# A change to a kernel

A Trainium2 kernel in raw Bass. Each change is traced through the code before it is run; then its result is given, and at the end why.

## The inputs

From the reference program:

~~~python
D_MODEL = 1024
BATCH = 1
SEQ = 512
DEPTH = 2
N_MIXERS = 4
F32 = jnp.float32
ROPE_THETA = 10000.0
DEEPNORM_ALPHA = (2.0 * DEPTH) ** 0.25
DEEPNORM_BETA = (8.0 * DEPTH) ** -0.25
LN_EPS = 1e-5
NEG_INF = -1e30
D_FF = ((8 * D_MODEL + 3 * 256 - 1) // (3 * 256)) * 256
RWKV_HEAD_DIM = 64
RWKV_HEADS = D_MODEL // RWKV_HEAD_DIM
RWKV_LORA_DECAY = 64
RWKV_LORA_ICLR = 64
RWKV_LORA_GATE = 128
RWKV_GN_EPS = 64e-5
GDN_HEAD_DIM = 128
GDN_HEADS = D_MODEL // GDN_HEAD_DIM
GDN_CONV = 4
GDN_CHUNK = 64
GDN_QKV = 3 * GDN_HEADS * GDN_HEAD_DIM
GDN_PROJ = 4 * GDN_HEADS * GDN_HEAD_DIM + 2 * GDN_HEADS
DIFF_HEADS = 8
DIFF_HEAD_DIM = D_MODEL // (2 * DIFF_HEADS)
ATTN_Q_BLOCK = 128
SWA_HEAD_DIM = 64
SWA_Q_HEADS = D_MODEL // SWA_HEAD_DIM
SWA_KV_HEADS = SWA_Q_HEADS // 8
SWA_WINDOW = 128
SWA_QKV = (SWA_Q_HEADS + 2 * SWA_KV_HEADS) * SWA_HEAD_DIM
N_MIXERS_2 = 2
SSD_D_INNER = 2 * D_MODEL
SSD_HEAD_DIM = 64
SSD_N_HEADS = SSD_D_INNER // SSD_HEAD_DIM
SSD_N_GROUPS = 4
def setup_inputs(seed=0):
    out = dict(first_inputs(seed))
    for name, value in second_inputs(seed + 1).items():
        if name != "x":
            out[name + "_2"] = value
    return out
def setup_inputs(seed=0):
    import zlib
    import numpy as np
    out = dict(_drawn_inputs(seed))
    spreads = {}
    factors = {'rwkv_w1': 5.496,
     'rwkv_w2': 5.271,
     'rwkv_a0': 3.896,
     'rwkv_gn_g': 6.497,
     'rwkv_gn_b': 7.539,
     'gdn_norm_g': 6.526,
     'ssd_conv_b_2': 3.652,
     'ssd_d_2': 8.0,
     'ssd_norm_w_2': 4.989,
     'moe_b_router_group_2': 8.0,
     'moe_b_router_expert_2': 8.0}
    for name, (base, spread) in spreads.items():
        noise = np.random.default_rng([zlib.crc32(name.encode()), seed]).standard_normal(out[name].shape)
        drawn = base * np.exp(spread * noise) if base else spread * noise
        out[name] = jnp.asarray(drawn.astype(out[name].dtype))
    for name, factor in factors.items():
        out[name] = (out[name] * factor).astype(out[name].dtype)
    return out
~~~

## The kernel

This version passes the check below. Parts that the changes do not touch are left out, as marked.

~~~python
import concourse.bass as bass
import numpy as np
from concourse import mybir
from concourse.alu_op_type import AluOpType as ALU
from contextlib import ExitStack
F32 = mybir.dt.float32
I32 = mybir.dt.int32
U32 = mybir.dt.uint32
ACT = mybir.ActivationFunctionType
AX = mybir.AxisListType
P = 128
T = 512
D = 1024
TT = T // P
DK = D // P
BANK = 512
LAYERS = 2
ALPHA = (2.0 * LAYERS) ** 0.25
# ... lines 19 to 32 left out
    def sb(self, name, shape, dt=F32):
        return self.stack.enter_context(self.nc.sbuf_tensor(f"{self.name}_{name}", shape, dt))
    def ps(self, name, shape, dt=F32):
        return self.stack.enter_context(self.nc.psum_tensor(f"{self.name}_{name}", shape, dt))
    def sem(self, name):
        s = self.stack.enter_context(self.nc.semaphore(f"{self.name}_{name}"))
        self.sems.append(s)
        return s
# ... lines 41 to 57 left out
        self.tile, self.sem, self.pieces, self.total = tile, sem, pieces, 0
# ... lines 59 to 67 left out
    def __init__(self, k, st, ring, shape, space=None):
# ... lines 69 to 81 left out
    def wait(self, eng, n):
        if n:
            eng.wait_ge(self.loaded[(n - 1) % self.count], 16 * ((n - 1) // self.count + 1))
        else:
            eng.wait_ge(self.ahead.sem, self.need)
# ... lines 87 to 93 left out
    def wait(self, eng, n):
        eng.wait_ge(self.loaded[n % self.count], 16 * (n // self.count + 1))
class Chain:
    def __init__(self, eng, sem, start=0):
        self.eng, self.sem, self.n = eng, sem, start
    def __call__(self, ins):
        self.n = self.n + 1
        ins.then_inc(self.sem, 1)
        self.eng.wait_ge(self.sem, self.n)
def accumulate(nc, out, pairs):
    for i, (lhsT, rhs) in enumerate(pairs):
        last = nc.tensor.matmul(out, lhsT, rhs, start=(i == 0), stop=(i == len(pairs) - 1))
    return last
def keep_busy(nc, k, out, n):
    for _ in range(n):
# ... lines 109 to 115 left out
    def __init__(self, nc, k, st, ada_w, ada_b, ga_dram, chunks, sums, per=4):
# ... lines 117 to 122 left out
        self.acc, self.bias, self.row = st.sb("ada_acc", [P, self.CW]), st.sb("ada_bias", [P, self.CW]), st.sb("ada_row", [1, self.CW])
# ... lines 124 to 202 left out
    ps = st.ps("ada_sums", [P, BANK])
# ... lines 204 to 391 left out
        V, g, b = self.nc.vector, self.k.cold[:, 0, self.at, :], self.k.cold[:, 1, self.at, :]
# ... lines 393 to 401 left out
    def vector_tile(self, step, tt, ys, ready=None, ps=None):
# ... lines 403 to 460 left out
        step = Chain(pool, self.pool_step)
        for tt in range(TT):
# ... lines 463 to 492 left out
        for tt in range(TT):
# ... lines 494 to 497 left out
def project_norm_stage(nc, k, name, h, n_k, w, ga_row, ln_g, ln_b, turn, out, at, ahead=True, follow=False):
    RING, PER = 4, 2
# ... lines 500 to 564 left out
            def _(dve):
                step = Chain(dve, dstep)
                norm.columns(step)
                dve.wait_ge(rows_in, 48 if ga is not None else 32)
                for tt in range(TT):
                    norm.vector_tile(step, tt, [y[:, tt, half, :] for half in range(2)],
                                     lambda half: dve.wait_ge(made, 2 * tt + half + 1), lambda q: y[:, q, :, :])
            @block.gpsimd
            def _(pool):
                pool.wait_ge(rows_in, 48 if ga is not None else 32)
                norm.pool(pool)
class Seven:
    BANKS, KH = 7, DK // 2
    P1, P5, P6, P7, P4 = range(5)
    def __init__(self, nc, k, st, name, width, fold=None):
        self.nc, self.k, self.width = nc, k, width
        self.fold = fold if fold is not None else (lambda ap: ap)
        self.ps = st.ps("seven", [P, self.BANKS, BANK])
# ... lines 583 to 636 left out
        V, f, u2, u3 = self.nc.vector, self.fold, self.u2[:, n % 2, :], self.u3[:, n % 2, :]
# ... lines 638 to 701 left out
    def row(self, m, i, j):
        return self.xr[:, j * self.KH:(j + 1) * self.KH, 2 * m + i, :]
# ... lines 704 to 706 left out
        V, s, x = self.nc.vector, self.s, self.x
# ... lines 708 to 730 left out
def ffn_stages(nc, k, l, w_in, w_out, ga_row, ln_g, ln_b, turn, out, ada_args):
    CW, RING = 256, 3
# ... lines 733 to 737 left out
            both, act_out = st.sb("both", [P, 2, 2, T]), st.sb("act_out", [P, 2, T])
# ... lines 739 to 741 left out
            silu_done, h_done = st.sem("silu_done"), st.sem("h_done")
# ... lines 743 to 755 left out
                def _(pool):
                    for n in range(len(pairs)):
                        ring.wait(pool, n)
                        seven.sums(pool, n, ring[n])
                    pool.wait_ge(seven.sums_done, 4 * len(pairs))
                @block.tensor
                def _(pe):
                    for n in range(len(pairs)):
                        if 2 <= n < adas + 2:
                            ada.tensor(pe, n - 2)
                        ring.wait(pe, n)
                        seven.products(pe, n, seven.operands(n, ring[n]))
# ... lines 768 to 810 left out
def inverse_stage(nc, k, name, lt, n_items):
    LEVELS = 7
    W = 4 * P
    with Stage(nc, name) as st:
# ... lines 815 to 818 left out
        tt_ = st.sb("tt", [P, 2, W])
        px, pz, pzt = st.ps("px", [P, 2, BANK]), st.ps("pz", [P, 2, BANK]), st.ps("pzt", [P, 2, BANK])
        src_in, masked, x_made, x_taken = st.sem("src_in"), st.sem("masked"), st.sem("x_made"), st.sem("x_taken")
        z_made, zt_made, t_joined, joined = st.sem("z_made"), st.sem("zt_made"), st.sem("t_joined"), st.sem("joined")
        N = n_items // 2
# ... lines 824 to 898 left out
def rwkv_stages(nc, k, p, x, ga_row, ln_g, ln_b, gn_g_row, gn_b_row, turn, out, ada_args):
    with Stage(nc, "rwkv") as outer:
# ... lines 901 to 906 left out
        with Stage(nc, "rwkv_proj") as st:
            CW, RING, BANKS = 256, 2, 5
# ... lines 909 to 921 left out
            ps = st.ps("ps", [P, BANKS, BANK])
# ... lines 923 to 944 left out
                def _(pool):
                    nc.gpsimd.memset(eps[:, :], 1e-6).then_inc(eps_in, 1)
                    for j in range(DK):
                        pool.wait_ge(exp_done, j + 1)
                        pool.wait_ge(prod_done, j + 1)
                        nc.gpsimd.tensor_tensor(kh[:, j, :], kh[:, j, :], cum[:, j, :], ALU.mult)
                        nc.gpsimd.tensor_tensor(ar[:, j, 1, :], ar[:, j, 1, :], er[:, j, :], ALU.mult).then_inc(scaled, 1)
# ... lines 952 to 1099 left out
        with Stage(nc, "rwkv_rec") as st:
            ITEMS, GR, LEVELS, HB = NC * 4, 4, 7, P // 2
            W = 4 * HB
            N, PHASES = ITEMS // 2, 7
# ... lines 1104 to 1118 left out
            px, pzt, ps = st.ps("px", [P, 2, BANK]), st.ps("pzt", [P, 2, BANK]), st.ps("ps", [P, 4, BANK])
            A, B, C_, D_ = range(4)
# ... lines 1121 to 1366 left out
                    def take_turned(c):
                        act.wait_ge(s["turn_made"], c + 1)
                        for half in range(2):
                            last = act.activation(bh[:, half * 4:half * 4 + 4, chunk(c)],
                                                  ps[:, A + half, :].rearrange("p (d t) -> p d t", d=4), ACT.Copy)
                        last.then_inc(s["turn_taken"], 1)
# ... lines 1373 to 1505 left out
                    def slot(i, q):
                        if i:
                            scan(*item(i, q))
                        elif q < 8:
                            mixes(q)
                        elif q < 12:
                            ada.part(dve, q - 8)
# ... lines 1513 to 1569 left out
        ps = st.ps("ps", [P, 4, BANK])
# ... lines 1571 to 1573 left out
            def _(pe):
                for n, (srcs, _) in enumerate(jobs):
                    if n >= 4:
                        pe.wait_ge((taken_a, taken_d)[n % 2], (n - 4) // 2 + 1)
                    for q in range(4):
                        last = nc.tensor.transpose(ps[:, n % 4, q * P:(q + 1) * P], srcs[q], k.ident[:, :])
                    last.then_inc(made, 1)
            @block.scalar
            def _(act):
                for n in range(0, len(jobs), 2):
                    act.wait_ge(made, n + 1)
                    act.activation(jobs[n][1], ps[:, n % 4, :].rearrange("p (a t) -> p a t", a=4), ACT.Copy).then_inc(taken_a, 1)
            @block.vector
            def _(dve):
                for n in range(1, len(jobs), 2):
                    dve.wait_ge(made, n + 1)
                    nc.vector.tensor_copy(jobs[n][1], ps[:, n % 4, :].rearrange("p (a t) -> p a t", a=4)).then_inc(taken_d, 1)
def gdn_stages(nc, k, a, ga_row, ln_g, ln_b, turn, out):
    H, HW = GDN_HEADS, P
    w_in = a["gdn_w_in"][0]
    with Stage(nc, "gdn") as outer:
# ... lines 1595 to 1599 left out
        with Stage(nc, "gdn_proj") as st:
            CW, RING, BANKS = 256, 2, 5
            w = [w_in[:, c * CW:(c + 1) * CW].rearrange("(k p) n -> p k n", p=P) for c in range(4 * D // CW)]
            small_w = w_in[:, 4 * D:4 * D + 2 * H]
            N_FEAT, GROUPS, UNITS = QKV_TILES, 2 * len(w), 2 * H
# ... lines 1605 to 1611 left out
            ps, norm = st.ps("ps", [P, BANKS, BANK]), st.ps("norm", [P, 2, BANK])
# ... lines 1613 to 1619 left out
            with nc.Block() as block:
# ... lines 1621 to 1633 left out
                def _(pool):
                    for n in range(UNITS):
                        pool.wait_ge(s["silu_done"], n + 1)
                        if n >= 2:
                            pool.wait_ge(s["norm_done"], n - 1)
                        nc.gpsimd.tensor_tensor(sq[:, n % 2, :], feat[:, n, :], feat[:, n, :], ALU.mult).then_inc(s["sq_done"], 1)
                @block.tensor
                def _(pe):
                    for g_ in range(GROUPS):
                        c = g_ // 2
                        if g_ >= BANKS:
                            before = g_ - BANKS
# ... lines 1646 to 1778 left out
        with Stage(nc, "gdn_rec") as st:
            ITEMS, LEVELS, HB, PHASES = NC * 2, 7, P // 2, 7
            N, W = ITEMS // 2, 4 * HB
            A, B, C_, D_ = range(4)
# ... lines 1783 to 1793 left out
            px, pzt, ps = st.ps("px", [P, 2, BANK]), st.ps("pzt", [P, 2, BANK]), st.ps("ps", [P, 4, 4, P])
# ... lines 1795 to 1806 left out
            with nc.Block() as block:
                @block.sync
                def _(sp):
                    sp.dma_start(gr[:, :], row_broadcast(a["gdn_norm_g"][0])).then_inc(s["row_in"], 16)
                    sp.wait_ge(s["row_in"], 16)
# ... lines 1812 to 1834 left out
                def _(pe):
# ... lines 1836 to 1897 left out
                    def slot(i, q):
# ... lines 1899 to 1957 left out
                def _(act):
# ... lines 1959 to 1961 left out
                    def take_turned(c):
                        act.wait_ge(s["turn_made"], c + 1)
                        for half in range(2):
                            last = act.activation(yt[:, half * 4:half * 4 + 4, chunk(c)], ps[:, A + half, :, :], ACT.Copy)
                        last.then_inc(s["turn_taken"], 1)
# ... lines 1967 to 1994 left out
                    def slot(i, q):
                        if i:
                            scan(*item(i, q))
                        elif q % PHASES == 1:
                            decay(2 + q // PHASES)
# ... lines 2000 to 2013 left out
                def _(dve):
# ... lines 2015 to 2047 left out
                    def gates(c):
# ... lines 2049 to 2087 left out
                    def slot(i, q):
                        if i:
                            scan(*item(i, q))
                        elif q % PHASES == 1:
                            arguments(2 + q // PHASES)
                        elif q % PHASES == 2:
                            take_low(2 + q // PHASES)
# ... lines 2095 to 2133 left out
SSD_HEADS, SSD_GROUPS, SSD_INNER = 32, 4, 2048
SSD_EPS = 1e-5
B_NORM_W = CONV * QKV_TILES
def ssd_stages(nc, k, a, ln_g, ln_b, turn, out):
    H, G, E, N, HP = SSD_HEADS, SSD_GROUPS, SSD_HEADS // SSD_GROUPS, P, 64
    GW = E * HP
    X_TILES, N_FEAT, TURNS = SSD_INNER // P, SSD_TILES, SSD_INNER // P + G
    w_in = a["ssd_w_in_2"][0]
    taps, bias = k.colc, k.colc[:, CONV * SSD_TILES:5 * SSD_TILES]
    with Stage(nc, "ssd") as outer:
        z = outer.sb("z", [P, TT, SSD_INNER])
        with Stage(nc, "ssd_mix") as mix:
            feat, xdt, bt = mix.sb("feat", [P, N_FEAT, T]), mix.sb("xdt", [P, TT, SSD_INNER]), mix.sb("bt", [P, TT, G * N])
            dt, da, cs, e_cs, e_rest, e_last = (mix.sb(n, [P, TT, H]) for n in ("dt", "da", "cs", "e_cs", "e_rest", "e_last"))
            with Stage(nc, "ssd_proj") as st:
                CW, RING, BANKS = 256, 2, 5
# ... lines 2150 to 2160 left out
                ps, turned = st.ps("ps", [P, BANKS, BANK]), st.ps("turned", [P, 2, BANK])
# ... lines 2162 to 2166 left out
                with nc.Block() as block:
# ... lines 2168 to 2182 left out
                    def _(pool):
                        pool.wait_ge(s["d_done"], 2)
                        for m in range(X_TILES):
                            pool.wait_ge(s["turn_made"], m + 1)
                            nc.gpsimd.tensor_tensor(feat[:, m, :], feat[:, m, :], d_col[:, m:m + 1].to_broadcast([P, T]), ALU.mult).then_inc(s["scaled"], 1)
                        pool.wait_ge(s["scaled"], X_TILES)
                    @block.tensor
                    def _(pe):
                        for g_ in range(GROUPS):
                            c = g_ // 2
                            if g_ >= BANKS:
                                before = g_ - BANKS
# ... lines 2195 to 2308 left out
            with Stage(nc, "ssd_scan") as st:
# ... lines 2310 to 2319 left out
                e2 = lambda ap: ap.rearrange("p (e n) -> p e n", e=E)
# ... lines 2321 to 2443 left out
                            nc.vector.tensor_tensor(yv[:, :], yv[:, :], y[:, b, :], ALU.add).then_inc(s["y_taken"], 1)
# ... lines 2445 to 2482 left out
                            nc.vector.tensor_tensor(m[:, b, :, :], dec[:, b, :, :], cb[:, g:g + 1, :].to_broadcast([P, E, P]), ALU.mult).then_inc(s["m_done"], 1)
# ... lines 2484 to 2489 left out
class Turned:
    def __init__(self, tile):
        self.tile = tile
    def __getitem__(self, key):
        _, kk, t = key
# ... lines 2495 to 2499 left out
NEG = -1e30
def attention_stages(nc, k, a, ln_g, ln_b, turn, out):
    R, G, H = STRIDE, ATT_GROUPS, ATT_HEADS
    HB = H * ATT_HD
    w_qkv = a["attn_w_qkv_2"][0]
    with Stage(nc, "att") as outer:
# ... lines 2506 to 2508 left out
        with Stage(nc, "att_tok") as tk:
            qk = tk.sb("qk", [P, R, G, 2, HB])
            cos, sin = tk.sb("cos", [P, R, ROPE_HALF]), tk.sb("sin", [P, R, ROPE_HALF])
            with Stage(nc, "att_proj") as st:
                RING, CB, CW = 2, 3 * G, SevenTokens.CW
# ... lines 2514 to 2521 left out
                pos_i, pos = st.sb("pos_i", [P, R], I32), st.sb("pos", [P, R])
# ... lines 2523 to 2550 left out
                    def _(pool):
                        for n in range(PIECES):
                            ring.wait(pool, n)
                            seven.sums(pool, n, ring[n])
                        pool.wait_ge(seven.sums_done, 4 * PIECES)
                    @block.tensor
                    def _(pe):
                        for n in range(PIECES):
                            ring.wait(pe, n)
                            if n == 0:
                                pe.wait_ge(seven.x_done, 2)
                            seven.products(pe, n, seven.operands(n, ring[n]))
# ... lines 2563 to 2625 left out
        with Stage(nc, "att_core") as st:
# ... lines 2627 to 2642 left out
            with nc.Block() as block:
                @block.gpsimd
                def _(pool):
# ... lines 2646 to 2648 left out
                    for base, sign in ((0, 1), (P, -1)):
                        step(nc.gpsimd.affine_select(out=m0[:, :, :, :], in_=m0[:, :, :, :], compare_op=ALU.is_ge, fill=NEG, base=base,
                                                     pattern=[[sign, R], [-sign, R], [-4 * sign, P]], channel_multiplier=4 * sign))
                    step(nc.gpsimd.memset(m12[:, 0, :], 0.0))
                    pool.wait_ge(s["bits_done"], 1)
                    for w in range(2):
                        step(nc.gpsimd.affine_select(out=m12[:, w, :], in_=m12[:, w, :], compare_op=ALU.is_ge, fill=NEG, base=0,
                                                     pattern=[[-1, P]], channel_multiplier=1))
# ... lines 2657 to 2700 left out
                def _(act):
# ... lines 2702 to 2707 left out
                    def take_turned(n):
                        b = n % 2
                        act.wait_ge(s["t_made"], n + 1)
                        if n >= 2:
                            act.wait_ge(s["o_made"], n - 1)
                        act.activation(pt[:, b, 0:4, :], pst[:, 0, :].rearrange("p (a t) -> p a t", a=4), ACT.Copy)
                        act.activation(pt[:, b, 4:6, :], pst[:, 1, 0:2 * P].rearrange("p (a t) -> p a t", a=2), ACT.Copy).then_inc(s["t_taken"], 1)
# ... lines 2715 to 2721 left out
                def _(dve):
# ... lines 2723 to 2729 left out
                    def first(n):
                        r, b, d = n // H, n % 2, n % DEEP
                        dve.wait_ge(s["s_made"], n + 1)
                        if n >= DEEP:
                            dve.wait_ge(s["exp_done"], n - DEEP + 1)
# ... lines 2735 to 2739 left out
                    def inverse_sum(n):
                        d = n % DEEP
                        dve.wait_ge(s["exp_done"], n + 1)
                        if n >= DEEP:
                            dve.wait_ge(s["norm_done"], n - DEEP + 1)
                        nc.vector.reciprocal(rl[:, d:d + 1], l[:, d:d + 1]).then_inc(s["inv_done"], 1)
# ... lines 2746 to 2761 left out
MOE_GROUPS, MOE_PER, MOE_EXPERTS, MOE_HIDDEN = 4, 8, 32, 512
SLOTS = 64
ASSIGN = 2 * T
FIRST = 32
MORE = ASSIGN // SLOTS
MAX_BLOCKS = FIRST + MORE
ROUNDS = T // SLOTS
def moe_stages(nc, k, a, l, turn, out):
    E, HID, HK = MOE_EXPERTS, MOE_HIDDEN, MOE_HIDDEN // P
    G, PER = MOE_GROUPS, MOE_PER
    HALF = D // 2
    y_rows = k.y_rows[l]
    with Stage(nc, f"moe{l}") as outer:
        gates = outer.sb("gates", [P, TT, 2])
        yf, yi = outer.sb("yf", [P, 2, TT]), outer.sb("yi", [P, TT, 2], U32)
        io, nblk, bend = (outer.sb(n, [P, E]) for n in ("io", "nblk", "bend"))
# ... lines 2778 to 2783 left out
        def slot(n):
            return n % 2, n // 2
        def gate_up(w, side):
            return wg[:, w, side, :, :]
        def down(w):
            return wd[:, w, :, :]
        halves = lambda w: w.rearrange("p (h k) n -> p h (k n)", h=2)
        def load_gate(sp, e, w):
            sp.dma_start(halves(gate_up(w, 0)), w_gate[:, e, :, :]).then_inc(gate_in[w], 16)
        def load_up(sp, e, w):
            sp.dma_start(halves(gate_up(w, 1)), w_up[:, e, :, :]).then_inc(up_in[w], 16)
# ... lines 2795 to 2801 stand in the diff
            mx, mi, tmp, m2 = (st.sb(n, [P, TT]) for n in ("mx", "mi", "tmp", "m2"))
            ohg, eg = st.sb("ohg", [P, TT, G]), st.sb("eg", [P, TT, G])
            es, e2, cand = (st.sb(n, [P, TT, PER]) for n in ("es", "e2", "cand"))
            oh = [st.sb(f"oh{j}", [P, TT, PER]) for j in range(2)]
            big = st.sb("big", [P, TT, G, PER])
            mj = st.sb("mj", [P, 2, TT, E])
            m = st.sb("m", [P, TT, E])
            cnt, bstart = st.sb("cnt", [P, E]), st.sb("bstart", [P, E])
            cmp_, limit = st.sb("cmp", [P, E, ROUNDS]), st.sb("limit", [P, ROUNDS])
            before, rank = st.sb("before", [P, TT, E]), st.sb("rank", [P, TT, E])
# ... lines 2812 to 2918 stand in the diff
            hs, h, ht = st.sb("hs", [P, 2, HH]), st.sb("h", [P, 2, HH]), st.sb("ht", [P, 2, HM, 2, SLOTS])
            wide, be = st.sb("wide", [P, MORE, E]), st.sb("be", [P, MORE])
# ... lines 2921 to 2929 stand in the diff
                return eng.value_load(info[0:1, B:B + 1], min_val=PAIRS, max_val=B // 2)
            with nc.Block() as block:
                @block.sync
                def _(sp):
                    def load(n, e, w, before):
                        sp.wait_ge(s["gate_made"], before + 1)
                        load_gate(sp, e, w)
                        sp.wait_ge(s["gu_made"], before + 1)
# ... lines 2938 to 2943 stand in the diff
                    with sp.Fori(LAST, end) as it:
                        for b in range(2):
                            n = 2 * it + b
                            e = sp.value_load(info[0:1, bass.ds(n, 1)], min_val=0, max_val=E - 1)
                            load(n, bass.ds(e, 1), slot(2 * LAST + b)[0], n - 2)
                @block.tensor
                def _(pe):
                    def gather(n, pair, b, q, part, first=False):
                        if part == 0:
                            pe.wait_ge(s["sel_done"], pair + 1)
                            if not first:
                                pe.wait_ge(s["xg_taken"], n)
# ... lines 2956 to 2959 left out
                        if part == 1:
                            last.then_inc(s["gathered"], 1)
                    def turn_rows(n, first=False):
                        pe.wait_ge(s["xg_taken"], n + 1)
                        if not first:
                            pe.wait_ge(s["xt_taken"], n)
                        for m in range(QUARTER):
                            last = nc.tensor.transpose(px[:, m, :], xg[:, m:HALF:QUARTER], k.ident[:, :])
                        last.then_inc(s["xt_made"], 1)
                    def one(n, b, w, use, ahead=None, first=False):
                        pe.wait_ge(s["xt_taken"], n + 1)
                        for side in range(2):
# ... lines 2972 to 2976 left out
                            last.then_inc(s[("gate_made", "gu_made")[side]], 1)
                        if ahead is not None:
                            gather(n + 1, *ahead, 0)
                        pe.wait_ge(s["h_done"], n + 1)
                        for m in range(HM):
                            last = nc.tensor.transpose(ph[:, m, :], h[:, b, m:HH:HM], k.ident[:, :])
                        last.then_inc(s["ht_made"], 1)
                        if ahead is not None:
                            gather(n + 1, *ahead, 1)
                        pe.wait_ge(s["ht_taken"], n + 1)
                        pe.wait_ge(down_in[w], 16 * use + 16)
                        if not first:
                            pe.wait_ge(s["y_taken"], n)
                        for kk in range(HK):
                            for half in range(2):
                                last = nc.tensor.matmul(py[half * SLOTS:(half + 1) * SLOTS, :], ht[:, b, kk % HM, kk // HM, :],
                                                        down(w)[:, kk, half * HALF:(half + 1) * HALF], start=(kk == 0), stop=(kk == HK - 1))
# ... lines 2994 to 2999 stand in the diff
                    for n in range(2 * LAST):
                        ahead = ((n + 1) // 2, (n + 1) % 2, (n + 1) // 2 % 2) if n + 1 < 2 * LAST else None
                        one(n, n % 2, *slot(n), ahead, n == 0)
                    end = pairs_end(pe)
                    with pe.Fori(LAST, end) as it:
                        for part in range(2):
                            gather(2 * it, it, 0, LAST % 2, part)
                        turn_rows(2 * it)
                        for b in range(2):
# ... lines 3009 to 3011 left out
                def _(act):
                    def one(n, b, use):
                        act.wait_ge(s["gate_made"], n + 1)
                        if use is not None:
                            act.wait_ge(s["h_done"], n - 1)
                        act.activation(hs[:, b, :], pg[:, b, 0, 0:HH], ACT.Silu).then_inc(s["silu_done"], 1)
                        act.wait_ge(s["y_made"], n + 1)
                        if use is not None:
                            act.wait_ge(stored[b], 32 * use)
                        act.activation(yb[:, b, :], py[:, :], ACT.Copy).then_inc(s["y_taken"], 1)
                        act.wait_ge(s["y_taken"], n + 1)
# ... lines 3023 to 3028 stand in the diff
                    end = pairs_end(act)
                    with act.Fori(LAST, end) as it:
                        for b in range(2):
# ... lines 3032 to 3037 stand in the diff
                    for b in range(2):
                        pool.wait_ge(stored[b], 32 * end)
                @block.vector
                def _(dve):
                    step = Chain(dve, s["dve_step"])
# ... lines 3043 to 3054 stand in the diff
                        dve.wait_ge(s["gathered"], n + 1)
                        if not first:
                            dve.wait_ge(s["xt_made"], n)
                        V.tensor_copy(xg[:, :], pxg[:, :]).then_inc(s["xg_taken"], 1)
                    def take_turned(n, b):
                        dve.wait_ge(s["xt_made"], n + 1)
                        V.tensor_copy(xt[:, b, :, :].rearrange("p (h m) s -> p m h s", h=2),
                                      px[:, :, :].rearrange("p m (h s) -> p m h s", h=2)).then_inc(s["xt_taken"], 1)
                    def one(n, b):
                        dve.wait_ge(s["silu_done"], n + 1)
                        dve.wait_ge(s["gu_made"], n + 1)
                        V.tensor_tensor(h[:, b, :], hs[:, b, :], pg[:, b, 1, 0:HH], ALU.mult).then_inc(s["h_done"], 1)
                        dve.wait_ge(s["ht_made"], n + 1)
                        V.tensor_copy(ht[:, b, :, :, :].rearrange("p m a s -> p m (a s)"), ph[:, :, :]).then_inc(s["ht_taken"], 1)
                    def blocks_beyond():
                        per_b = lambda ap: ap.rearrange("p (a e) -> p a e", a=1).to_broadcast([P, MORE, E])
                        per_e = lambda ap: ap.unsqueeze(2).to_broadcast([P, MORE, E])
                        step(V.tensor_tensor(wide[:, :, :], per_b(bend[:, :]), per_e(io[:, 0:MORE]), ALU.is_le))
                        step(V.tensor_reduce(be[:, :], wide[:, :, :], AX.X, ALU.add))
                        step(V.tensor_scalar(be[:, :], be[:, :], float(E - 1), None, ALU.min))
                        step(V.tensor_copy(info[:, 0:FIRST], io[:, :]))
                        step(V.tensor_copy(info[:, FIRST:B], be[:, :]))
                        step(V.tensor_tensor(odd[:, :], io[:, 0:MORE:2], bend[:, E - 1:E].to_broadcast([P, MORE // 2]), ALU.is_lt))
# ... lines 3078 to 3089 stand in the diff
                        if n + 1 < 2 * LAST:
                            take_rows(n + 1)
                            take_turned(n + 1, (n + 1) % 2)
                        if n % 2 == 0 and n // 2 + 2 < LAST:
                            select(n // 2 + 2, n // 2 % 2)
                    end = pairs_end(dve)
                    with dve.Fori(LAST, end) as it:
                        select(it, LAST % 2)
                        take_rows(2 * it)
# ... lines 3099 to 3104 left out
        with Stage(nc, f"merge{l}") as st:
# ... lines 3106 to 3112 left out
            rows_in, dstep = st.sem("rows_in"), st.sem("dve_step")
# ... lines 3114 to 3134 left out
                def _(pe):
                    for tt in range(TT if turn is not None else 0):
                        if tt >= 2:
                            pe.wait_ge(norm.taken_a, tt - 1)
                        norm.tensor_tile(pe, tt, ps[:, tt % 2, :, :])
# ... lines 3140 to 3181 left out
        sb = lambda name, shape, dt=F32: stack.enter_context(nc.sbuf_tensor(name, shape, dt))
# ... lines 3183 to 3185 left out
        k.ut = sb("ut", [P, DK, T + 1])
        k.ident, k.ones, k.per_head = sb("ident", [P, P]), sb("ones", [P, P]), sb("per_head", [P, P])
        k.causal, k.level = sb("causal", [P, 2, P]), sb("level", [P, 7, P])
# ... lines 3189 to 3208 left out
        k.router = Router(k, kept.sem("router_in"), a)
# ... lines 3210 to 3225 left out
class Router:
# ... lines 3227 to 3230 left out
        self.w, self.b, self.sem, self.a = tile[:, 0:DK, :], tile[:, DK, :], sem, a
    def load(self, sp, l):
        a, G = self.a, MOE_GROUPS
# ... lines 3234 to 3237 left out
    def wait(self, eng, l):
        eng.wait_ge(self.sem, self.COUNT * (l + 1))
# ... lines 3240 to 3257 left out
~~~

## The check

Each version is built for the chip and then run in the instruction-level simulator with its race detector on. The run must end, and the outputs must be finite and agree with the reference within bounds. A version can fail by a data race, a semaphore race, a deadlock, NaN or inf, wrong values, a read of memory that it has not written, or a refusal by the build. The simulator fills memory that was never written with NaN and refuses most reads of bytes that still belong to an earlier tile. The race detector takes semaphore waits and drains, with what follows from them, as order. Queue order serves between TensorE's matmuls and transposes, except in the row-tile case below; on another engine it does not order a compute instruction's write after an earlier compute instruction's read, whatever the distance. It also counts as data races, when nothing orders them, two engines on one PSUM bank and 32-partition quadrant, reads included; two matmuls from different row tiles of one tiling mode into one bank and quadrant; and two Pool instructions in which different Q7 cores both read or both write the same 16 partitions, the cores being counted from each operand's start partition. A wait on an engine's compute instruction covers its earlier compute instructions. Most reads of SBUF or PSUM bytes last written under another tensor's name are refused, padding included.

## Change 1, to the kernel above

~~~diff
--- before.py
+++ after.py
@@ -2795,7 +2795,14 @@
         def load_down(sp, e, w):
             sp.dma_start(halves(down(w)), w_down[:, e, :, :]).then_inc(down_in[w], 16)
         one_of = lambda e: slice(e, e + 1)
-        with Stage(nc, f"route{l}") as st:
+        with Stage(nc, f"experts{l}") as st:
+            HH = HID // 2
+            HM = HH // P
+            QUARTER = DK // 2
+            PAIRS = FIRST // 2
+            LAST = PAIRS - 1
+            B = MAX_BLOCKS
+            FAR = 2048
             wr, br = k.router.w, k.router.b
             iom = st.sb("iom", [P, PER])
             lg = st.sb("lg", [P, TT, G + E])
@@ -2812,107 +2819,9 @@
             pos, picked = st.sb("pos", [P, TT, E]), st.sb("picked", [P, 2, TT, E])
             late, early, place = st.sb("late", [P, TT, E]), st.sb("early", [P, E]), st.sb("place", [P, E])
             ew, gw = st.sb("ew", [P, TT]), st.sb("gw", [P, TT])
-            plg, prk, pct = st.ps("plg", [P, TT, G + E]), st.ps("prk", [P, TT, E]), st.ps("pct", [P, TT, E])
-            names = ("logits_made", "iota_done", "dve_step", "exp_asked", "exp_done", "m_done", "counted")
-            s = {n: st.sem(n) for n in names}
-            with nc.Block() as block:
-                @block.sync
-                def _(sp):
-                    for n in range(2):
-                        w, _ = slot(n)
-                        load_gate(sp, one_of(n), w)
-                        load_up(sp, one_of(n), w)
-                        load_down(sp, one_of(n), w)
-                @block.tensor
-                def _(pe):
-                    k.router.wait(pe, l)
-                    for tt in range(TT):
-                        last = accumulate(nc, plg[:, tt, :], [(k.ut[:, kk, 1 + tt * P:1 + (tt + 1) * P], wr[:, kk, :]) for kk in range(DK)])
-                    last.then_inc(s["logits_made"], 1)
-                    pe.wait_ge(s["m_done"], 1)
-                    nc.tensor.matmul(pct[:, :, :], k.ones[:, :], m[:, :, :], start=True, stop=True).then_inc(s["counted"], 1)
-                    nc.tensor.matmul(prk[:, :, :], k.causal[:, 0, :], m[:, :, :], start=True, stop=True).then_inc(s["counted"], 1)
-                @block.scalar
-                def _(act):
-                    act.wait_ge(s["exp_asked"], 1)
-                    act.activation(eg[:, :, :], eg[:, :, :], ACT.Exp).then_inc(s["exp_done"], 1)
-                    act.wait_ge(s["exp_asked"], 2)
-                    act.activation(ew[:, :], ew[:, :], ACT.Exp).then_inc(s["exp_done"], 1)
-                @block.gpsimd
-                def _(pool):
-                    nc.gpsimd.iota(io[:, :], pattern=[[1, E]], base=0, channel_multiplier=0, allow_small_or_imprecise_dtypes=True).then_inc(s["iota_done"], 1)
-                    nc.gpsimd.iota(iom[:, :], pattern=[[1, PER]], base=-64, channel_multiplier=0, allow_small_or_imprecise_dtypes=True).then_inc(s["iota_done"], 1)
-                @block.vector
-                def _(dve):
-                    step = Chain(dve, s["dve_step"])
-                    V = nc.vector
-                    dve.wait_ge(s["iota_done"], 2)
-                    step(V.tensor_scalar(limit[:, :], io[:, 0:ROUNDS], float(SLOTS), None, ALU.mult))
-                    step(V.tensor_scalar(early[:, :], io[:, :], float(SLOTS), None, ALU.mult))
-                    step(V.memset(before[:, 0, :], 0.0))
-                    k.router.wait(dve, l)
-                    dve.wait_ge(s["logits_made"], 1)
-                    bt = lambda ap, n: ap.unsqueeze(2).to_broadcast([P, TT, n])
-                    row = lambda ap, n: ap.rearrange("p (a n) -> p a n", a=1).to_broadcast([P, TT, n])
-                    step(V.tensor_tensor(lg[:, :, :], plg[:, :, :], row(br, G + E), ALU.add))
-                    def arg_max(vals, n, onehot, scratch, best):
-                        step(V.tensor_reduce(best, vals, AX.X, ALU.max))
-                        step(V.tensor_tensor(scratch, vals, bt(best, n), ALU.is_equal))
-                        step(V.tensor_tensor(scratch, scratch, row(iom[:, 0:n], n), ALU.mult))
-                        step(V.tensor_reduce(mi[:, :], scratch, AX.X, ALU.min))
-                        step(V.tensor_tensor(onehot, row(iom[:, 0:n], n), bt(mi[:, :], n), ALU.is_equal))
-                    gl = lg[:, :, 0:G]
-                    arg_max(gl, G, ohg[:, :, :], eg[:, :, :], mx[:, :])
-                    step(V.tensor_tensor(eg[:, :, :], gl, bt(mx[:, :], G), ALU.subtract))
-                    dve.sem_inc(s["exp_asked"], 1)
-                    le = lg[:, :, G:].rearrange("p t (g e) -> p t g e", g=G)
-                    in_group = ohg[:, :, :].unsqueeze(3).to_broadcast([P, TT, G, PER])
-                    step(V.tensor_tensor(big[:, :, :, :], le, in_group, ALU.mult))
-                    step(V.tensor_reduce(es[:, :, :], big[:, :, :, :].rearrange("p t g e -> p t e g"), AX.X, ALU.add))
-                    arg_max(es[:, :, :], PER, oh[0][:, :, :], cand[:, :, :], mx[:, :])
-                    step(V.scalar_tensor_tensor(e2[:, :, :], oh[0][:, :, :], NEG, es[:, :, :], ALU.mult, ALU.add))
-                    arg_max(e2[:, :, :], PER, oh[1][:, :, :], cand[:, :, :], m2[:, :])
-                    step(V.tensor_tensor(ew[:, :], m2[:, :], mx[:, :], ALU.subtract))
-                    dve.sem_inc(s["exp_asked"], 1)
-                    for j in range(2):
-                        step(V.tensor_tensor(mj[:, j, :, :].rearrange("p t (g e) -> p t g e", g=G), in_group,
-                                             oh[j][:, :, :].unsqueeze(2).to_broadcast([P, TT, G, PER]), ALU.mult))
-                    V.tensor_tensor(m[:, :, :], mj[:, 0, :, :], mj[:, 1, :, :], ALU.add).then_inc(s["m_done"], 1)
-                    dve.wait_ge(s["exp_done"], 2)
-                    step(V.tensor_reduce(gw[:, :], eg[:, :, :], AX.X, ALU.add))
-                    step(V.tensor_scalar(tmp[:, :], ew[:, :], 1.0, ALPHA, ALU.add, ALU.mult))
-                    step(V.tensor_tensor(gw[:, :], gw[:, :], tmp[:, :], ALU.mult))
-                    step(V.reciprocal(gates[:, :, 0], gw[:, :]))
-                    step(V.tensor_tensor(gates[:, :, 1], gates[:, :, 0], ew[:, :], ALU.mult))
-                    dve.wait_ge(s["counted"], 1)
-                    for tt in range(1, TT):
-                        step(V.tensor_tensor(before[:, tt, :], before[:, tt - 1, :], pct[:, tt - 1, :], ALU.add))
-                    step(V.tensor_tensor(cnt[:, :], before[:, TT - 1, :], pct[:, TT - 1, :], ALU.add))
-                    dve.wait_ge(s["counted"], 2)
-                    step(V.tensor_tensor(rank[:, :, :], before[:, :, :], prk[:, :, :], ALU.add))
-                    step(V.tensor_tensor(cmp_[:, :, :], cnt[:, :].unsqueeze(2).to_broadcast([P, E, ROUNDS]),
-                                         limit[:, :].rearrange("p (a r) -> p a r", a=1).to_broadcast([P, E, ROUNDS]), ALU.is_gt))
-                    step(V.tensor_reduce(nblk[:, :], cmp_[:, :, :], AX.X, ALU.add))
-                    step(V.tensor_scalar(nblk[:, :], nblk[:, :], -1.0, 0.0, ALU.add, ALU.max))
-                    step(V.tensor_tensor_scan(bend[:, :], k.ones[:, 0:E], nblk[:, :], 0.0, ALU.mult, ALU.add))
-                    step(V.tensor_tensor(bstart[:, :], bend[:, :], nblk[:, :], ALU.subtract))
-                    step(V.tensor_scalar(place[:, :], bstart[:, :], float(SLOTS), float((FIRST - 1) * SLOTS), ALU.mult, ALU.add))
-                    step(V.tensor_tensor(place[:, :], place[:, :], early[:, :], ALU.subtract))
-                    step(V.tensor_scalar(late[:, :, :], rank[:, :, :], float(SLOTS), None, ALU.is_ge))
-                    step(V.tensor_tensor(late[:, :, :], late[:, :, :], row(place[:, :], E), ALU.mult))
-                    step(V.tensor_tensor(late[:, :, :], late[:, :, :], row(early[:, :], E), ALU.add))
-                    step(V.tensor_tensor(pos[:, :, :], rank[:, :, :], late[:, :, :], ALU.add))
-                    for j in range(2):
-                        step(V.tensor_tensor(picked[:, j, :, :], pos[:, :, :], mj[:, j, :, :], ALU.mult))
-                    step(V.tensor_reduce(yf[:, :, :], picked[:, :, :, :], AX.X, ALU.add))
-        with Stage(nc, f"experts{l}") as st:
-            HH = HID // 2
-            HM = HH // P
-            QUARTER = DK // 2
-            PAIRS = FIRST // 2
-            LAST = PAIRS - 1
-            B = MAX_BLOCKS
+            key = st.sb("key", [P, TT, 2])
             seat = st.sb("seat", [P, P])
+            near = st.sb("near", [P, SLOTS])
             hit, sel = st.sb("hit", [P, 2, TT, P]), st.sb("sel", [P, 2, TT, P])
             xg, xt = st.sb("xg", [P, HALF]), st.sb("xt", [P, 2, DK, SLOTS])
             yb = st.sb("yb", [P, 2, HALF])
@@ -2921,9 +2830,12 @@
             odd, rowf = st.sb("odd", [P, MORE // 2]), st.sb("rowf", [P, 1])
             pxg, px, pg, ph, py = (st.ps("pxg", [P, HALF]), st.ps("px", [P, QUARTER, P]), st.ps("pg", [P, 2, 2, BANK]),
                                    st.ps("ph", [P, HM, P]), st.ps("py", [P, HALF]))
+            plg = py[:, 0:TT * (G + E)].rearrange("p (t n) -> p t n", t=TT)
+            pct, prk = (ap[:, 0, :].rearrange("p (t e) -> p t e", t=TT) for ap in (px, ph))
             stored = [st.sem(f"stored{b}") for b in range(2)]
-            names = ("seat_done", "dve_step", "hit_done", "sel_done", "moved", "gathered", "xg_taken", "xt_made", "xt_taken", "gate_made", "gu_made", "silu_done", "h_done", "ht_made", "ht_taken",
-                     "y_made", "y_taken", "info_done")
+            names = ("logits_made", "iota_done", "exp_asked", "exp_done", "m_done", "counted", "seat_done", "dve_step",
+                     "hit_done", "sel_done", "moved", "gathered", "xg_taken", "xt_made", "xt_taken", "gate_made",
+                     "gu_made", "silu_done", "h_done", "ht_made", "ht_taken", "y_made", "y_taken", "info_done")
             s = {n: st.sem(n) for n in names}
             def pairs_end(eng):
                 eng.wait_ge(s["info_done"], 1)
@@ -2938,6 +2850,11 @@
                         load_up(sp, e, w)
                         sp.wait_ge(s["y_made"], before + 1)
                         load_down(sp, e, w)
+                    for n in range(2):
+                        w, _ = slot(n)
+                        load_gate(sp, one_of(n), w)
+                        load_up(sp, one_of(n), w)
+                        load_down(sp, one_of(n), w)
                     for n in range(2, 2 * LAST):
                         load(n, one_of(n), slot(n)[0], n - 2)
                     end = pairs_end(sp)
@@ -2994,6 +2911,13 @@
                             if kk == HK // 2 - 1 and ahead is not None:
                                 turn_rows(n + 1)
                         last.then_inc(s["y_made"], 1)
+                    k.router.wait(pe, l)
+                    for tt in range(TT):
+                        last = accumulate(nc, plg[:, tt, :], [(k.ut[:, kk, 1 + tt * P:1 + (tt + 1) * P], wr[:, kk, :]) for kk in range(DK)])
+                    last.then_inc(s["logits_made"], 1)
+                    pe.wait_ge(s["m_done"], 1)
+                    nc.tensor.matmul(pct[:, :, :], k.ones[:, :], m[:, :, :], start=True, stop=True).then_inc(s["counted"], 1)
+                    nc.tensor.matmul(prk[:, :, :], k.causal[:, 0, :], m[:, :, :], start=True, stop=True).then_inc(s["counted"], 1)
                     for part in range(2):
                         gather(0, 0, 0, 0, part, True)
                     turn_rows(0, True)
@@ -3023,6 +2947,10 @@
                         for half in range(2):
                             act.dma_start(y_rows[bass.ds(n * SLOTS, SLOTS), half * HALF:(half + 1) * HALF],
                                           yb[half * SLOTS:(half + 1) * SLOTS, b, :]).then_inc(stored[b], 16)
+                    act.wait_ge(s["exp_asked"], 1)
+                    act.activation(eg[:, :, :], eg[:, :, :], ACT.Exp).then_inc(s["exp_done"], 1)
+                    act.wait_ge(s["exp_asked"], 2)
+                    act.activation(ew[:, :], ew[:, :], ACT.Exp).then_inc(s["exp_done"], 1)
                     for p in range(LAST):
                         for b in range(2):
                             one(2 * p + b, b, p if p else None)
@@ -3032,6 +2960,10 @@
                             one(2 * it + b, b, it)
                 @block.gpsimd
                 def _(pool):
+                    nc.gpsimd.iota(io[:, :], pattern=[[1, E]], base=0, channel_multiplier=0, allow_small_or_imprecise_dtypes=True).then_inc(s["iota_done"], 1)
+                    nc.gpsimd.iota(iom[:, :], pattern=[[1, PER]], base=-64, channel_multiplier=0, allow_small_or_imprecise_dtypes=True).then_inc(s["iota_done"], 1)
+                    nc.gpsimd.iota(near[:, :], pattern=[[1, SLOTS]], base=-FAR, channel_multiplier=0,
+                                   allow_small_or_imprecise_dtypes=True).then_inc(s["iota_done"], 1)
                     nc.gpsimd.iota(seat[:, :], pattern=[[1, P]], base=0, channel_multiplier=0,
                                    allow_small_or_imprecise_dtypes=True).then_inc(s["seat_done"], 1)
                     end = pairs_end(pool)
@@ -3043,12 +2975,12 @@
                     V = nc.vector
                     def select(p, q, first=False):
                         if not first:
-                            dve.wait_ge(s["moved"], p)
+                            dve.wait_ge(s["moved"], p - 1)
                             dve.wait_ge(s["sel_done"], p)
                         V.tensor_tensor(hit[:, :, :, :], yf[:, :, :].unsqueeze(3).to_broadcast([P, 2, TT, P]),
                                         seat[:, :].rearrange("p (j t n) -> p j t n", j=1, t=1).to_broadcast([P, 2, TT, P]),
                                         ALU.is_equal).then_inc(s["hit_done"], 1)
-                        dve.wait_ge(s["hit_done"], p + 1)
+                        dve.wait_ge(s["hit_done"], p)
                         V.tensor_tensor(sel[:, q, :, :], hit[:, 0, :, :], hit[:, 1, :, :], ALU.add).then_inc(s["sel_done"], 1)
                         V.tensor_scalar(yf[:, :, :], yf[:, :, :], -float(P), None, ALU.add).then_inc(s["moved"], 1)
                     def take_rows(n, first=False):
@@ -3078,12 +3010,75 @@
                         step(V.tensor_reduce(rowf[:, :], odd[:, :], AX.X, ALU.add))
                         step(V.tensor_scalar(rowf[:, :], rowf[:, :], float(PAIRS), None, ALU.add))
                         V.tensor_copy(info[:, B:B + 1], rowf[:, :]).then_inc(s["info_done"], 1)
+                    dve.wait_ge(s["iota_done"], 3)
+                    step(V.tensor_scalar(limit[:, :], io[:, 0:ROUNDS], float(SLOTS), None, ALU.mult))
+                    step(V.tensor_scalar(early[:, :], io[:, :], float(SLOTS), None, ALU.mult))
+                    step(V.memset(before[:, 0, :], 0.0))
+                    k.router.wait(dve, l)
+                    dve.wait_ge(s["logits_made"], 1)
+                    bt = lambda ap, n: ap.unsqueeze(2).to_broadcast([P, TT, n])
+                    row = lambda ap, n: ap.rearrange("p (a n) -> p a n", a=1).to_broadcast([P, TT, n])
+                    step(V.tensor_tensor(lg[:, :, :], plg[:, :, :], row(br, G + E), ALU.add))
+                    def arg_max(vals, n, onehot, scratch, best):
+                        step(V.tensor_reduce(best, vals, AX.X, ALU.max))
+                        step(V.tensor_tensor(scratch, vals, bt(best, n), ALU.is_equal))
+                        step(V.tensor_tensor(scratch, scratch, row(iom[:, 0:n], n), ALU.mult))
+                        step(V.tensor_reduce(mi[:, :], scratch, AX.X, ALU.min))
+                        step(V.tensor_tensor(onehot, row(iom[:, 0:n], n), bt(mi[:, :], n), ALU.is_equal))
+                    gl = lg[:, :, 0:G]
+                    arg_max(gl, G, ohg[:, :, :], eg[:, :, :], mx[:, :])
+                    step(V.tensor_tensor(eg[:, :, :], gl, bt(mx[:, :], G), ALU.subtract))
+                    dve.sem_inc(s["exp_asked"], 1)
+                    le = lg[:, :, G:].rearrange("p t (g e) -> p t g e", g=G)
+                    in_group = ohg[:, :, :].unsqueeze(3).to_broadcast([P, TT, G, PER])
+                    step(V.tensor_tensor(big[:, :, :, :], le, in_group, ALU.mult))
+                    step(V.tensor_reduce(es[:, :, :], big[:, :, :, :].rearrange("p t g e -> p t e g"), AX.X, ALU.add))
+                    arg_max(es[:, :, :], PER, oh[0][:, :, :], cand[:, :, :], mx[:, :])
+                    step(V.scalar_tensor_tensor(e2[:, :, :], oh[0][:, :, :], NEG, es[:, :, :], ALU.mult, ALU.add))
+                    arg_max(e2[:, :, :], PER, oh[1][:, :, :], cand[:, :, :], m2[:, :])
+                    step(V.tensor_tensor(ew[:, :], m2[:, :], mx[:, :], ALU.subtract))
+                    dve.sem_inc(s["exp_asked"], 1)
+                    for j in range(2):
+                        step(V.tensor_tensor(mj[:, j, :, :].rearrange("p t (g e) -> p t g e", g=G), in_group,
+                                             oh[j][:, :, :].unsqueeze(2).to_broadcast([P, TT, G, PER]), ALU.mult))
+                    V.tensor_tensor(m[:, :, :], mj[:, 0, :, :], mj[:, 1, :, :], ALU.add).then_inc(s["m_done"], 1)
+                    dve.wait_ge(s["counted"], 1)
+                    for tt in range(1, TT):
+                        step(V.tensor_tensor(before[:, tt, :], before[:, tt - 1, :], pct[:, tt - 1, :], ALU.add))
+                    dve.wait_ge(s["counted"], 2)
+                    step(V.tensor_tensor(rank[:, :, :], before[:, :, :], prk[:, :, :], ALU.add))
+                    step(V.scalar_tensor_tensor(key[:, :, :], m[:, :, 0:2], -float(FAR), rank[:, :, 0:2], ALU.mult, ALU.add))
+                    V.tensor_tensor(sel[:, 0, :, :].rearrange("p t (b n) -> p t b n", b=2), key[:, :, :].unsqueeze(3).to_broadcast([P, TT, 2, SLOTS]),
+                                    near[:, :].rearrange("p (t b n) -> p t b n", t=1, b=1).to_broadcast([P, TT, 2, SLOTS]),
+                                    ALU.is_equal).then_inc(s["sel_done"], 1)
+                    step(V.tensor_tensor(cnt[:, :], before[:, TT - 1, :], pct[:, TT - 1, :], ALU.add))
+                    step(V.tensor_tensor(cmp_[:, :, :], cnt[:, :].unsqueeze(2).to_broadcast([P, E, ROUNDS]),
+                                         limit[:, :].rearrange("p (a r) -> p a r", a=1).to_broadcast([P, E, ROUNDS]), ALU.is_gt))
+                    step(V.tensor_reduce(nblk[:, :], cmp_[:, :, :], AX.X, ALU.add))
+                    step(V.tensor_scalar(nblk[:, :], nblk[:, :], -1.0, 0.0, ALU.add, ALU.max))
+                    step(V.tensor_tensor_scan(bend[:, :], k.ones[:, 0:E], nblk[:, :], 0.0, ALU.mult, ALU.add))
+                    step(V.tensor_tensor(bstart[:, :], bend[:, :], nblk[:, :], ALU.subtract))
+                    step(V.tensor_scalar(place[:, :], bstart[:, :], float(SLOTS), float((FIRST - 1) * SLOTS), ALU.mult, ALU.add))
+                    step(V.tensor_tensor(place[:, :], place[:, :], early[:, :], ALU.subtract))
+                    take_rows(0, True)
+                    step(V.tensor_scalar(late[:, :, :], rank[:, :, :], float(SLOTS), None, ALU.is_ge))
+                    step(V.tensor_tensor(late[:, :, :], late[:, :, :], row(place[:, :], E), ALU.mult))
+                    step(V.tensor_tensor(late[:, :, :], late[:, :, :], row(early[:, :], E), ALU.add))
+                    step(V.tensor_tensor(pos[:, :, :], rank[:, :, :], late[:, :, :], ALU.add))
+                    take_turned(0, 0)
+                    for j in range(2):
+                        step(V.tensor_tensor(picked[:, j, :, :], pos[:, :, :], mj[:, j, :, :], ALU.mult))
+                    step(V.tensor_reduce(yf[:, :, :], picked[:, :, :, :], AX.X, ALU.add))
                     dve.wait_ge(s["seat_done"], 1)
                     step(V.tensor_copy(yi[:, :, :], yf[:, :, :].rearrange("p j t -> p t j")))
-                    select(0, 0, True)
-                    take_rows(0, True)
-                    take_turned(0, 0)
-                    select(1, 1)
+                    step(V.tensor_scalar(yf[:, :, :], yf[:, :, :], -float(P), None, ALU.add))
+                    select(1, 1, True)
+                    dve.wait_ge(s["exp_done"], 2)
+                    step(V.tensor_reduce(gw[:, :], eg[:, :, :], AX.X, ALU.add))
+                    step(V.tensor_scalar(tmp[:, :], ew[:, :], 1.0, ALPHA, ALU.add, ALU.mult))
+                    step(V.tensor_tensor(gw[:, :], gw[:, :], tmp[:, :], ALU.mult))
+                    step(V.reciprocal(gates[:, :, 0], gw[:, :]))
+                    step(V.tensor_tensor(gates[:, :, 1], gates[:, :, 0], ew[:, :], ALU.mult))
                     blocks_beyond()
                     for n in range(2 * LAST):
                         one(n, n % 2)
~~~

### Trace

**Step 1. Hunks in order.**
- Hunk 1: stage `route{l}` disappears. Its tiles now live in `experts{l}`, whose constants move up. `FAR = 2048` is new.
- Hunk 2: the route PSUM tensors, semaphores and block go. Tiles `key` [P,4,2] and `near` [P,64] are added.
- Hunk 3: `plg` becomes a view of `py`, `pct` of `px`, `prk` of `ph`. Six semaphore names join the list.
- Hunk 4: sync gets the loads for blocks 0 and 1.
- Hunk 5: PE gets the router, `pct` and `prk` matmuls before `gather(0, ...)`.
- Hunk 6: ACT gets the two Exp instructions.
- Hunk 7: Pool gets three iotas before `seat`.
- Hunk 8: `select` waits on `moved` p-1 and `hit_done` p.
- Hunk 9: DVE gets the routing chain. It writes `sel[:, 0]` directly, calls `take_rows(0)` and `take_turned(0, 0)` early, subtracts P from `yf`, calls `select(1, 1, True)`, and computes the gates late.

**Step 2. Space and names.** The moved tiles are small: `mj`, `picked`, `cmp_` and the `before`/`rank` pair take 1 KiB each, `lg` takes 576 B, and all together come to about 8.5 KiB per partition. The stage's own tiles take about 28 KiB (`hit`, `sel`, `xt`, `yb` 4 KiB each). The weights, two slots of 16+16+16 KiB, make 96 KiB. That is about 133 KiB plus kept tiles whose total is not printed; growth is small. PSUM gains no tensor. `m` on PE is the tile: `for m in range(...)` sits only inside `turn_rows` and `one`, so it is local there. `before` is a parameter only inside sync's `load`. No name is left unbound in the printed lines.

**Step 3. View shapes.** `plg` uses 4*36 = 144 columns of `py` (512). `px[:, 0, :]` has 128 columns and splits to (4,32). `ph[:, 0, :]` does too. Each matmul output lies inside one bank. The four router groups run one after another in the `py` bank, so a later start clears only bits of finished groups, which the Trainium skill's PSUM page says leaves data intact. The tensor names of bytes written and read are the same, since all are views.

**Step 4. Can DVE still read `pct` when PE transposes into `px`?** The last reader of `pct` is `step(V.tensor_tensor(cnt[:, :], before..., pct[:, TT - 1, :]))`, which comes after `sel_done` has reached 1. PE is therefore free to run `gather(0)` during it, but that writes `pxg`. `turn_rows(0, True)` begins with `pe.wait_ge(s["xg_taken"], 1)`, and `xg_taken` comes from `take_rows(0, True)`, issued after the `cnt` step has been waited for. Reads of `pct` are closed by that wait.

**Step 5. The other two views.** `prk` is read once, by `rank`, under a step before `sel_done`; `ph` is next written after `h_done` 1, far later. `plg` is read by `lg` under a step before `m_done`, and PE passes `m_done` before anything later. While DVE reads the `px` bank for `before`, PE may write `prk` in `ph`, a separate tensor. `py` takes a full-bank matmul in the existing code, so it starts at a bank; `ph` does not share one with `px`, whose 512 columns fill its bank.

**Step 6. Are the new `sel[:, 0]` values those of pair 0?** The old form placed rank < 64 of expert e at 64e + rank, and seats 0..127 cover experts 0 and 1. Now key = -2048*m + rank and near = n - 2048, n in 0..63. With m = 1, rank = 5: key -2043 matches n = 5. With m = 1, rank = 64: key -1984, above the largest near -1985, no match. With m = 0: key >= 0, no match. `m` is at most 1, as the second choice differs from the first through NEG. All integers are exact in fp32. Columns (b n) give 64b + n, the same seat. Shapes [P,4,2,64] agree on all three operands, and all are in SBUF.

**Step 7. Initialisation.** `near` is written by the third iota and DVE waits `iota_done` 3, which only all three can meet. `iom` and `io` are covered too. `before[:, 0, :]` is memset under a step. `key` reads `m`, written without a step; `counted` 1 follows PE's wait on `m_done`, and that closes it. `sel` is read by PE after `sel_done` 1.

**Step 8. `select` counts.** Before `select(1)`: `sel_done` 1, `hit_done` 0, `moved` 0. `select(1, 1, True)` makes `hit_done` 1, waits 1, then `sel_done` 2 and `moved` 1. `select(2, 0)` waits `moved` 1 and `sel_done` 2, makes `hit_done` 2 and waits 2. Static calls end at p = 14 (n = 24), leaving `moved` 14, `sel_done` 15 and `hit_done` 14. In the loop, it = 15 waits `moved` 14, `sel_done` 15, then `hit_done` 15. Every wait names exactly the needed increment, and PE's `pair + 1` on `sel_done` keeps its meaning.

**Step 9. `yf` values and hazards.** `yi` is copied from `yf` under a step, then `yf` loses P once under a step, so `select(1)` sees positions relative to seat 128. `select(1)` subtracts P again for pair 2. `hit` is rewritten only after `sel_done` p, which covers its read. `sel[:, 0]` is rewritten by `select(2, 0)` after `take_rows(1)` waited `gathered` 2, so both of PE's gathers of pair 0 are complete.

**Step 10. Could early `take_rows` and `take_turned` deadlock?** PE after `counted` 2: gather on `sel_done` 1 (issued by DVE already), `gathered` 1, wait `xg_taken` 1. DVE meets `gathered` 1 and gives `xg_taken`. PE transposes and gives `xt_made` 1. DVE's `take_turned(0, 0)` meets it. PE then enters `one(0)` and waits for `xt_taken` 1, given there. The middle lines of `gather` are left out; its printed waits are `sel_done` and `xg_taken`.

**Step 11. ACT and gates.** `exp_asked` 1 follows the stepped `eg` subtraction; nothing on DVE touches `eg` or `ew` until `exp_done` 2, since the expert `arg_max` calls scratch in `cand`. ACT runs both Exps before any `one`, and needs only DVE's routing for them. `gates` are finished under steps before the block ends, for the merge stage.

**Step 12. Sync and the dynamic end.** The six loads of blocks 0 and 1 precede `load(2, ...)`, which waits `gate_made` 1, so slot 0 is overwritten only after its use. `info_done` still comes from `blocks_beyond`, now after the gates. Sync, PE, ACT and DVE reach `pairs_end` only after the static blocks; Pool waits from the start and feeds nobody. `bend`, `io` are ready by steps and `iota_done`. No router load is printed in this stage, so `wr` and `br` stay in place.

**Step 13. Weighing.** No fault follows from the printed lines. The riskiest new access is the PE transpose into `px` over `pct`, whose last reader `cnt` comes after `sel_done`; `pe.wait_ge(s["xg_taken"], n + 1)` in `turn_rows` closes it. Next are the shifted counts in `select`, which agree at 1, 2, 14 and 15. The remaining doubt is the unprinted space total. The forecast is a pass.

Verdict before the run: it passes the check (chance of passing: 90 in 100).

### Result

The version passed the check. It also gave the right result on a Trainium2 chip.

## Why change 1 passed

A near version failed with a data race:

~~~text
PsumBankConflict: PSUM bank conflict (core 0): DVE READ(experts0_px) and the earlier PE WRITE(experts0_px) both use PSUM bank 1, partitions 0-31, and nothing orders them: the earlier instruction is PE instruction #8538 and engine DVE is only synchronized with PE instructions through #8537.
Prior Instruction I-19573 :  PE Matmult out=[dt.float32@experts0_px_set+128:[[512, 128], [1, 128]]] in=[dt.float32@experts0_m_set:[[128, 128], [1, 128]], dt.float32@causal_set:[[256, 128], [1, 128]]] start_tensor_calc=True stop_tensor_calc=True tile_size=(128, 128) tile_position=(0, 0)  update:S[experts0_counted]++1
[cut]
~~~

From that version to this one:

~~~diff
--- before.py
+++ after.py
@@ -2832,5 +2832,5 @@
                                    st.ps("ph", [P, HM, P]), st.ps("py", [P, HALF]))
             plg = py[:, 0:TT * (G + E)].rearrange("p (t n) -> p t n", t=TT)
-            pct, prk = (px[:, j, :].rearrange("p (t e) -> p t e", t=TT) for j in (0, 1))
+            pct, prk = (ap[:, 0, :].rearrange("p (t e) -> p t e", t=TT) for ap in (px, ph))
             stored = [st.sem(f"stored{b}") for b in range(2)]
             names = ("logits_made", "iota_done", "exp_asked", "exp_done", "m_done", "counted", "seat_done", "dve_step",
~~~

The easiest break is between the two counting matmuls. PE issues the one into `pct`, then the one into `prk`, without a wait between them. DVE passes `dve.wait_ge(s["counted"], 1)` after the first and reads `pct[:, tt - 1, :]` for `before`, while the second may still be writing.

`px` is [P, 4, 128] in fp32, 2 KiB per partition, so it is one bank. The near version put both views there, `px[:, j, :]` for j in (0, 1). The message names exactly this: I-19573 writes `experts0_px_set+128`, the second view, reads `causal` and increments `experts0_counted`. It is PE #8538, and DVE is synchronized only through #8537, likely the `pct` matmul. Disjoint columns do not help. The rule, from the message and the Trainium skill's PSUM page, is that two engines whose accesses nothing orders must be kept apart by bank or quadrant.

The passing line takes `ap[:, 0, :]` for ap in (px, ph), so the `prk` write falls in `ph`, outside `px`'s full bank. DVE reads `prk` only after `counted` 2. The old stage had separate `ps` tensors for the two. The next write of `px`, in `turn_rows`, waits for `xg_taken`, after the last `pct` read in `cnt`. `ph` is next written after `h_done` 1.

The trace in hindsight. The forecast was right. Step 5 decided it: "PE may write `prk` in `ph`, a separate tensor", with `px`'s 512 columns filling its bank. Step 13 ranks the later transpose into `px` as riskiest; the near run shows the `prk` placement as the one that broke.

Step 11 is false in "nothing on DVE touches `eg` or `ew` until `exp_done` 2": DVE writes `ew` after the first `exp_asked`; that write is stepped before the second, which ACT awaits.

Step 12 is false in "Pool waits from the start and feeds nobody": Pool first issues four iotas, and DVE waits for `iota_done` 3 and `seat_done` 1.

Step 10 left unseen lines of `gather` open. The pass settles that and step 2's unprinted space total.

To carry over. When separate PSUM tensors are folded into views of others, check for each view that an engine reads after a partial semaphore count whether a later matmul, not yet waited for, writes the same bank and quadrant, even at other columns.
